# A change to a kernel

A Trainium2 kernel in Tile. Each change is traced through the code before it is run; then its result is given, and at the end why.

## The inputs

From the reference program:

~~~python
D_MODEL = 1024
BATCH = 1
SEQ = 256
DEPTH = 2
CTX_LEN = 256
GRID_W = 64
N_MIXERS = 2
D_FF = 4 * D_MODEL
S5_GROUP_CH = 16
S5_GROUPS = D_MODEL // S5_GROUP_CH
S5_STATE = 64
S5_DT_MIN = 1e-3
S5_DT_MAX = 1e-1
GDN_KEY_HEADS = 8
GDN_VALUE_HEADS = 16
GDN_HEAD_DIM = 128
GDN_QK_DIM = GDN_KEY_HEADS * GDN_HEAD_DIM
GDN_V_DIM = GDN_VALUE_HEADS * GDN_HEAD_DIM
GDN_CHUNK = 64
GDN_CONV = 5
GDN_IN_DIM = 2 * GDN_QK_DIM + 2 * GDN_V_DIM + 4 * GDN_VALUE_HEADS
N_S5_LAYERS = (DEPTH + 1) // 2
N_GDN_LAYERS = DEPTH // 2
NORM_EPS = 1e-6
kernel_name = 'hybrid_s5_gated_deltanet_dit'
~~~

The reference program's inputs, by name, type and shape:

~~~text
x: float32 [1, 256, 1024]
c: float32 [1, 1024]
ctx: float32 [1, 256, 1024]
c_ctx: float32 [1024]
ada_w: float32 [2, 1024, 6144]
ada_b: float32 [2, 6144]
norm1_w: float32 [2, 1024]
norm2_w: float32 [2, 1024]
mlp_w1: float32 [2, 1024, 4096]
mlp_w2: float32 [2, 4096, 1024]
s5_lam_re: float32 [1, 2, 64, 64]
s5_lam_im: float32 [1, 2, 64, 64]
s5_log_dt: float32 [1, 2, 64]
s5_b_re: float32 [1, 2, 64, 64, 16]
s5_b_im: float32 [1, 2, 64, 64, 16]
s5_c_re: float32 [1, 2, 64, 16, 64]
s5_c_im: float32 [1, 2, 64, 16, 64]
s5_d: float32 [1, 1024]
s5_w_glu: float32 [1, 1024, 2048]
gdn_w_in: float32 [1, 1024, 6208]
gdn_conv_w: float32 [1, 5, 4096]
gdn_a_log: float32 [1, 2, 16]
gdn_dt_bias: float32 [1, 2, 16]
gdn_onorm_w: float32 [1, 128]
gdn_w_out: float32 [1, 2048, 1024]
final_norm_w: float32 [1024]
~~~

## The kernel

This version passes the check below. Parts that the changes do not touch are left out, as marked.

~~~python
from contextlib import ExitStack
import numpy as np
import concourse.bass as bass
import concourse.tile as tile
from concourse import mybir
from concourse._compat import with_exitstack
F32 = mybir.dt.float32
F32R = mybir.dt.float32r
F16 = mybir.dt.float16
BF16 = mybir.dt.bfloat16
AF = mybir.ActivationFunctionType
OP = mybir.AluOpType
# ... lines 13 to 18 left out
        self.slots = {}
        self.slot = {}
# ... lines 21 to 150 left out
        self.gen, self.prio, self.after, self.eng = gen, prio, [a for a in after if a], eng
        self.end, self.ready, self.gate = None, 0.0, None
        self.held = False
def drive(clock, tasks, grain=0.25, until=None):
    live = [t for t in tasks if t.end is None]
    while live and not (until and all(t.end is not None for t in until)):
# ... lines 157 to 249 left out
    live = [[x[2] if len(x) > 2 else 0, x[1], x[0]] for x in gens]
    live = [[s * n, n, g] for s, n, g in live]
# ... lines 252 to 263 left out
class K:
    def __init__(self, ctx, tc, ins, outs):
        self.tc, self.nc, self.I, self.O = tc, Timed(tc), ins, outs
# ... lines 267 to 274 left out
        self.naux = 0
# ... lines 276 to 279 left out
    def bank(self, name, tag="bank", **kw):
        return self.ps.tile([128, 512], F32, name=name, tag=tag, **kw)
    def pin(self, ins):
        return self.tc.keep_in_program_order(ins)
# ... lines 284 to 316 left out
    def ada(self, l, b, pool):
        nc = self.nc
        acc = self.bank(f"ada{l}{b}", "ada", bufs=1)
# ... lines 320 to 342 left out
        tp = self.bank(f"adat{l}{b}", "aux", bufs=self.naux) if self.naux else self.bank(f"adat{l}{b}")
# ... lines 344 to 494 left out
    def s5_we(self, b):
# ... lines 496 to 498 left out
        eb = self.ebx[b] = self.bank("ebx", "hold", bufs=2)[:, 0:256].rearrange("p (k l d g) -> p k l d g", k=2, l=8, d=2)
# ... lines 500 to 516 left out
    def s5_in(self, b):
        nc = self.nc
        for d in range(2):
            Sin = []
            for q in range(2):
                yield from self.Sslots.take()
                tp = self.bank("sint")
# ... lines 524 to 533 left out
            xp = self.bank("xin")
# ... lines 535 to 571 left out
    def s5_k(self, p, late):
# ... lines 573 to 576 left out
        for e in range(2):
            b = 2 * p + e
            Vv, W0, C0 = self.Vt[b], self.W0[b], self.C0[b]
            sp = self.bank("strip")
# ... lines 581 to 603 left out
        for e in range(2):
            b = 2 * p + e
            yp = self.bank("yl")
# ... lines 607 to 642 left out
    def s5_u(self, pool):
# ... lines 644 to 653 left out
        mp = self.bank("mod5")
# ... lines 655 to 681 left out
    def s5_out(self, b, s):
# ... lines 683 to 689 left out
        yp = self.bank("yp", "hold", bufs=2)
# ... lines 691 to 743 left out
class K2(K):
    def wsplit(self, src, shape, eng):
        nc = self.nc
        raw = self.wraw.tile([128, 1024], F32, name="wraw", tag="wraw")
# ... lines 748 to 759 left out
    def gate_bcast(self, l, vec, streams, scale, gates, name, tag=None, pool=None):
        nc = self.nc
        b, h = divmod(vec, 2)
        row = (pool or gates).tile([128, 512], F32, name=name + "r", **(dict(tag="Hs" if pool is self.late else "hf", bufs=2) if pool else {}))
        nc.sync.dma_start(row, self.arow[l, b])
        out = {}
        for s in streams:
            sel = (C_SELX, C_SELC)[s]
            g = out[s] = gates.tile([128, 1024], F32, name=f"{name}{s}", **(dict(tag=name) if pool else {}))
            for jj in range(2):
                j = 2 * h + jj
                ps = self.bank("gb", tag or "aux", bufs=self.naux) if tag or self.naux else self.bank("gb")
                nc.tensor.matmul(ps, self.consts[32 * j:32 * j + 32, sel:sel + 128], row[32 * j:32 * j + 32], start=True, stop=True)
                nc.vector.tensor_scalar(g[:, jj * 512:jj * 512 + 512], ps, scale, None, op0=OP.mult)
        return out
# ... lines 775 to 785 left out
    def norm_tile(self, pool, xt, l, vec, sc, s, hh, hl, t):
# ... lines 787 to 794 left out
        for half in range(2):
            tp = self.bank("ntp", "aux", bufs=self.naux)
# ... lines 797 to 807 left out
            o = [h[:, t // 2, 4 * half:4 * half + 4, cs] for h in (hh, hl)]
# ... lines 809 to 813 left out
            raw = self.wraw.tile([128, 1024], F32, name="wraw", tag="wraw")
# ... lines 815 to 848 left out
    def glu(self, s, pool):
        nc = self.nc
        g1 = self.gate_bcast(0, 2, (1 - s,), 0.5, self.gl, "g1", pool=pool)[1 - s]
        yield
        for cg in range(4):
            ps = [self.bank("glu") for _ in range(2)]
# ... lines 855 to 876 left out
    def mlp(self, pool, hh, hl, xr, gate, order, done):
# ... lines 878 to 881 left out
        def second(g, h1):
            h1h, h1l = h1
            ws = self.stream.get(4)
            for t in order:
                for dh in range(2):
                    ps = self.bank("w2")
# ... lines 888 to 899 left out
        for g in range(8):
# ... lines 901 to 904 left out
            def first(ft, s):
                if ft not in banks:
                    banks[ft] = self.bank("w1")
                fs = slice(ft * 128, ft * 128 + 128)
                o = banks[ft] if s is None else banks[ft][:, 256 * s:256 * s + 256]
                for dt in range(8):
                    wh, wl = ws[dt // 2]
                    self.mm3(o, wh[:, dt % 2, fs], wl[:, dt % 2, fs], self.cols(hh, dt, s), self.cols(hl, dt, s), dt == 0, dt == 7)
# ... lines 913 to 930 left out
    def final(self, pool, xl):
# ... lines 932 to 936 left out
        for t in range(2):
            nc.scalar.activation(y[:, t], xl[t], AF.Square, accum_out=ss[:, t:t + 1])
        r = self.rpow(ss, 2, 1.0 / D)
        for t in range(2):
            nc.vector.scalar_tensor_tensor(y[:, t], xl[t], r[:, t:t + 1], fw, op0=OP.mult, op1=OP.mult)
            nc.sync.dma_start(self.O[t * 128:t * 128 + 128], y[:, t])
def s5_phase(ctx, k):
    nc = k.nc
    with ExitStack() as cs:
# ... lines 946 to 956 left out
        def ecs(b):
            p = k.bank("ecx")[:, 0:256]
# ... lines 959 to 969 left out
        VD = ()
        NV = 7
        we, ws, ins, V, Kk, outs = [], [], [], {}, {}, []
        k.early = E = k.pool(ce, "early", 1)
        k.ada_init(mid)
        lam = E.tile([128, 3, 64], F32, name="lam")
        nc.sync.dma_start(lam, k.I["lam"])
        nc.sync.dma_start(k.consts, k.I["consts"])
        ld = k.ada_load(0, 0, room)
        next(ld)
        k.sel = E.tile([128, 2, 320], F32, name="sel")
        nc.sync.dma_start(k.sel, k.I["sel"].rearrange("p a b c -> p a (b c)"))
        k.s5_wload(0)
        k.s5_vload(0, mid)
        nc.sync.dma_start(k.vecs, k.I["vecs"])
        s5d = mid.tile([128, 16], F32, name="s5d")
        nc.sync.dma_start(s5d, k.I["s5d"])
        for _ in range(3):
            next(ld)
        xg = k.s5_xn()
        for _ in range(8):
            next(xg)
        nc.gpsimd.memset(k.nsg[0:64], 1.0)
        nc.gpsimd.memset(k.nsg[64:128], -1.0)
        nc.gpsimd.tensor_tensor(k.dm, k.consts[:, C_MD:C_MD + 16].unsqueeze(1).to_broadcast([128, 16, 16]),
                                s5d.unsqueeze(2).to_broadcast([128, 16, 16]), op=OP.mult)
        k.s5_powers(lam)
        more = [(0, 1), (0, 2)]
        lds = T(seq(ld, *(k.ada_load(l, b) for l, b in more)), 0, [], "sync")
        a0 = T(k.ada(0, 0, mid), 0, [], "tensor")
        a1 = T(seq(*(k.ada(l, b, mid) for l, b in more)), 9, [a0], "tensor")
        xn = T(xg, 1, [], "vector")
        u = T(k.s5_u(mid), 2, [a0, xn], "vector")
        for b in range(8):
            we.append(T(k.s5_we(b), 2, we[-1:], "tensor"))
            ws.append(T(k.s5_w(b), 3, ws[-1:] + we[-1:], "vector"))
            ins.append(T(k.s5_in(b), 4, [ws[b], u] + ins[-2:-1], "tensor"))
        Ec = []
        for b in range(8):
            Ec.append(T(ecs(b), 1, Ec[-1:] + [V.get(b - 3)], "tensor"))
            if b >= NV:
                break
            V[b] = T(vgen(b), 5, [V.get(b - 1 - (b - 1 in VD)), Ec[b]], "gpsimd")
        k.Kslots = Slots(0)
        for p in range(NV // 2):
            Kk[p] = T(k.s5_k(p, mid), 7, [V[2 * p + 1], u, ws[2 * p + 1]], "tensor")
        rest = drive(k.clock, [lds, a0, a1, xn, u] + we + ws + ins + Ec + list(V.values()) + list(Kk.values()), until=ins + Ec)
        ce.close()
        k.late = k.pool(cs, "late", 1, reuse_waits="tile")
        k.yT = k.late.tile([128, 8, 512], F32, name="yT")
        k.ktp = k.pool(ck, "kt", 1, side="right", reuse_waits="tile")
        k.Kslots.free = NKT
        scan = [T(k.s5_scan(0, 31), 0, [], "vector"), T(k.s5_scan(31, 63), 0, [], "vector")]
        scan[0].after += ins
        scan[1].after = [scan[0]]
        for b in range(NV, 8):
            V[b] = T(vgen(b), 5, [V.get(b - 1 if b not in VD and b - 1 not in VD else b - 2), Ec[b]] if b not in VD else [Ec[b]], "vector" if b in VD else "gpsimd")
        for p in range(NV // 2, 4):
            Kk[p] = T(k.s5_k(p, mid), 2, [V[2 * p + 1]], "tensor")
        for b in range(8):
            outs.append(T(k.s5_out(b, 0), 1, [Kk[b // 2], scan[0]] + outs[-1:], "tensor"))
        rest = drive(k.clock, rest + scan + [V[b] for b in range(NV, 8)] + [Kk[p] for p in range(NV // 2, 4)] + outs,
                     until=outs + [a1, lds])
        ck.close()
        res = k.pool(ctx, "res", 1, side="right", reuse_waits="tile")
        xr = [res.tile([128, 1024], F32, name=f"xr{t}") for t in range(4)]
        for t in range(4):
            nc.sync.dma_start(xr[t], k.I["ctx" if t < 2 else "x"][t % 2 * 128:t % 2 * 128 + 128])
        cg = ctx.enter_context(ExitStack())
        k.glu_init(k.pool(cg, "glu", 1, side="right", reuse_waits="tile"), xr)
        blocks = [(k.I["w_glu"][cg, t], (2, 512)) for s in range(2) for cg in range(4) for t in range(4)]
        ld, sp = T(k.w_load(blocks), 0, [], "sync"), T(k.w_split(blocks), 0, [], "scalar")
        ys = [[], []]
        for b in range(8):
            ys[0].append(T(k.y_split(0, b), 0, [], "scalar"))
        for b in range(8):
            outs.append(T(k.s5_out(b, 1), 1, [Kk[b // 2], scan[1]] + outs[-1:], "tensor"))
            ys[1].append(T(k.y_split(1, b), 0, [outs[-1]], "scalar"))
        glu = T(k.glu(0, k.late), 4, [], "tensor")
        rest = drive(k.clock, rest + outs + ys[0] + ys[1] + [glu, ld, sp], until=ys[1] + [glu])
    return xr, cg, rest
NEG = -1e30
M_INC, M_U, M_A, M_ID, M_OFF, M_G, NCONST2 = 0, 128, 256, 896, 960, 1024, 1026
NPR, NT, NQK, NCH, NHI, NRB, LZ = 1, 2, 4, 3, 2, 3, 2
MS = (0, 1, 1, 0, 2, 3, 3, 2)
def host_consts2():
    c = np.zeros((128, NCONST2), np.float32)
    p = np.arange(128) % 64
    J, I = p[:, None], np.arange(64)[None, :]
    for d in range(2):
        c[:, M_INC + 64 * d:M_INC + 64 * d + 64] = np.where((I >= J, I <= J)[d], 0.0, NEG)
        a, b = (J, I) if d == 0 else (I, J)
        c[:, M_U + 64 * d:M_U + 64 * d + 64] = (I == J) | ((a % 2 == 0) & (b == a + 1))
        i, j = (J, I) if d == 0 else (I, J)
        for n, s in enumerate((2, 4, 8, 16, 32)):
            m = (i // (2 * s) == j // (2 * s)) & (i % (2 * s) >= s) & (j % (2 * s) < s)
            o = M_A + 64 * (5 * d + n)
            c[:, o:o + 64] = m | (I == J)
    c[:, M_ID:M_ID + 64] = I == J
    c[:, M_OFF:M_OFF + 64] = -1.0 * (I != J)
    r = np.arange(128)
    c[:, M_G] = np.where(r % 32 >= 16, 0.0, np.where(r < 64, -1.0, 1.0))
    c[:, M_G + 1] = (r % 32 < 16) & (r >= 64)
    return c
def host_layout2(i):
    out = host_weights(i)
    out["consts2"] = np.ascontiguousarray(host_consts2(), dtype=np.float32)
    return out
class K3(K2):
    def gdn_init(self, pool):
        nc, V, G = self.nc, self.nc.vector, self.nc.gpsimd
        P = self.g = pool
        c2 = self.c2 = P.tile([128, NCONST2], F32, name="c2")
        nc.sync.dma_start(c2, self.I["consts2"])
        self.cw = P.tile([128, 32, 5], F32, name="cw")
        nc.sync.dma_start(self.cw, self.I["conv"])
        self.onh = P.tile([128, 1], F32, name="on")
        nc.sync.dma_start(self.onh, self.I["onorm"])
        self.pp, self.npp = [], 0
        for n in range(2):
            t = P.tile([128, 524], F32, name=f"pp{n}")
            self.pin(G.memset(t, 0.0))
            self.pp.append(t)
        self.id16 = P.tile([128, 64], F16, name="id16")
        self.pin(G.tensor_copy(self.id16, c2[:, M_ID:M_ID + 64]))
        self.idm2 = P.tile([128, 128], F16, name="idm2")
        self.pin(G.tensor_scalar(self.idm2, self.ident, -2.0, None, op0=OP.mult))
        self.id1k = P.tile([128, 64], F32, name="id1k")
        self.pin(G.tensor_scalar(self.id1k, c2[:, M_ID:M_ID + 64], 1024.0, None, op0=OP.mult))
        V.tensor_scalar(self.cw, self.cw, 0.5, None, op0=OP.mult)
        V.tensor_scalar(self.onh, self.onh, 0.5, None, op0=OP.mult)
        self.nb, self.lo = [], []
        for n in range(2):
            for L, name in ((self.nb, "nb"), (self.lo, "lo")):
                L.append(P.tile([128, 8, 128], F16, name=f"{name}{n}"))
        self.cb = [self.bank(f"c{n}", f"c{n}", bufs=1) for n in range(NCH)]
        self.nhi, self.loeng = NHI, (G, V)
        self.wslot, self.hslot, self.wq = Slots(4), Slots(NHI), []
        self.pslot, self.cslot, self.fslot = Slots(NPR), Slots(2), Slots(2)
        self.oslot = [Slots(1) for _ in range(NCH)]
        self.v2 = []
        for x in range(NCH):
            self.v2.append([P.tile([128, 2, 128], F32, name=f"v2{x}{n}") for n in range(2)])
    def swapped(self, x, h, d, n):
        v = x[h, 1, d]
        ms = x.ap[1][0]
        return bass.AP(tensor=v.tensor, offset=v.offset, ap=[list(v.ap[0]), [2 * ms, 2], [-ms, 2], [1, n]])
    def gdn_gates(self, tmp, o):
        nc, V, G = self.nc, self.nc.vector, self.nc.gpsimd
        P, c2 = self.g, self.c2
        gc = tmp.tile([128, 2], F32, name="gc")
        nc.sync.dma_start(gc, self.I["gcol"])
        ps = o.pop("ps")
        room = iter(("ub0", "ub1", "ub0", "ub1", "ub0", "ub1", "N", "N"))
        def t():
            tag = next(room)
            return self.gw.tile([128, 512], F32, name="gt", tag=tag, bufs=2 if tag == "N" else NRB)
        gs, gm = c2[:, M_G:M_G + 1], c2[:, M_G + 1:M_G + 2]
        s, a, e = t(), t(), t()
        V.tensor_scalar(s, ps, gs, gc[:, 0:1], op0=OP.mult, op1=OP.add)
        self.pslot.give()
        V.scalar_tensor_tensor(a, s, -1.0, s, op0=OP.mult, op1=OP.max)
        nc.scalar.activation(e, a, AF.Exp, scale=-1.0)
        yield
        z, z2 = t(), t()
        q, r = a, t()
        V.tensor_scalar(z, e, 2.0, None, op0=OP.add)
        V.reciprocal(z, z)
        V.tensor_tensor(z, z, e, op=OP.mult)
        V.tensor_tensor(z2, z, z, op=OP.mult)
        yield
        V.tensor_scalar(r, z2, 2.0 / 15, None, op0=OP.mult)
        for k in (13, 11, 9, 7, 5, 3):
            V.scalar_tensor_tensor(r, r, 2.0 / k, z2, op0=OP.add, op1=OP.mult)
        yield
# ... lines 1145 to 1151 stand in the diff
        V.tensor_tensor(co, gs, ea, op=OP.subtract)
        lg = e
        V.tensor_scalar(lg, q, co, None, op0=OP.mult)
        GR = z2
        V.tensor_copy(GR[0:64], lg[0:64])
        m = z
        for d in range(2):
            r = slice(64 + 32 * d, 96 + 32 * d)
            G.memset(m[r], 1.0)
            G.memset(m[r, (0 if d == 0 else 63):512:64], 0.0)
            f = lambda x: x[r] if d == 0 else bass.AP(tensor=x.tensor, offset=x[r].offset + 511, ap=[list(x[r].ap[0]), [-1, 512]])
            V.tensor_tensor_scan(f(GR), f(m), f(lg), 0.0, op0=OP.mult, op1=OP.add)
        self.grd = self.dram.tile([2, 16, 512], F32, name="grd")
        for d in range(2):
            for h2 in range(2):
                r = 64 + 32 * d + h2
                dst = bass.AP(tensor=self.grd.tensor, offset=self.grd.offset + 8192 * d + 64 * h2, ap=[[1024, 8], [128, 8], [1, 64]])
                nc.sync.dma_start(dst, GR[r:r + 16:2].rearrange("p (c i) -> p c i", i=64))
        yield
        tp = self.tr("gtp")
        for b in range(4):
            nc.tensor.transpose(tp[:, b * 128:b * 128 + 128], GR[:, b * 128:b * 128 + 128], self.ident)
        lp = self.tr("glp")
        for k in range(8):
            for d in range(2):
                c = k if d == 0 else (3 - k if k < 4 else 11 - k)
                last = c * 64 + (63 if d == 0 else 0)
                o = k * 32 + d * 16
                nc.tensor.matmul(lp[:, o:o + 16], GR[64:128, last:last + 1].to_broadcast([64, 128]),
                                 self.ident[64:128, 64 + 32 * d:64 + 32 * d + 16], start=(k == 0 and d == 0), stop=(k == 7 and d == 1),
                                 skip_group_check=True)
        gt = t().rearrange("p (a b c d) -> p a b c d", a=4, b=2, c=2)
        V.tensor_copy(gt.rearrange("p a b c d -> p (a b c d)"), tp)
        gl = t()[:, 0:256].rearrange("p (a b c) -> p a b c", a=8, b=2)
        V.tensor_copy(gl.rearrange("p a b c -> p (a b c)"), lp[:, 0:256])
        self.gp = P.tile([128, 4, 2, 16], F32, name="gpn")
        V.tensor_tensor(self.gp, gt[:, :, 1, :, 0:16], gt[:, :, 0, :, 0:16], op=OP.subtract)
        self.egl = P.tile([128, 8, 2, 16], F32, name="egl")
        nc.scalar.activation(self.egl, gl, AF.Exp)
        gn = tmp.tile([128, 4, 2, 16], F32, name="gn")
        V.tensor_copy(gn, gt[:, :, 1, :, 0:16])
        self.egs = P.tile([128, 4, 2, 16], F32, name="egs")
        self.vsc = P.tile([128, 4, 2, 16], F32, name="vsc")
        pr = lambda x: x.rearrange("p (a b) h -> p a b h", a=2)
        glv = gl.rearrange("p (k e) d h -> p k e d h", e=2)
        for par in range(2):
            h = slice(64 * par, 64 * par + 64)
            for eo in range(2):
                d = eo ^ par
                src = lambda x: self.swapped(x, h, 1, 16) if d else pr(x[h, :, 0])
                V.tensor_copy(pr(self.egs[h, :, eo]), src(gn))
                V.tensor_tensor(pr(self.vsc[h, :, eo]), pr(glv[h, :, eo, d]), src(self.gp), op=OP.subtract)
        nc.scalar.activation(self.egs, self.egs, AF.Exp)
        nc.scalar.activation(self.vsc, self.vsc, AF.Exp)
        self.egs = self.egs.rearrange("p a b h -> p (a b) h")
        self.neg = P.tile([128, 8, 16], F32, name="neg")
        G.tensor_scalar(self.neg, self.egs, -1.0, None, op0=OP.mult)
        self.vsc = self.vsc.rearrange("p a b h -> p (a b) h")
        yield
    def gdn_proj(self, streams, out):
        while not self.wq:
            yield HOLD
        wh, wl = self.wq.pop(0)
        yield from self.pslot.take()
        ps = self.bank("proj", "pr", bufs=NPR)
        for n, s in enumerate(streams):
            o = ps if s is None else ps[:, 256 * s:256 * s + 256] if len(streams) > 1 else ps[:, 0:256]
            for dt in range(8):
                self.mm3(o, wh[:, dt], wl[:, dt], self.cols(self.hh, dt, s), self.cols(self.hl, dt, s), dt == 0, dt == 7)
                if dt == 7 and n == len(streams) - 1:
                    self.hslot.give()
                if dt % 2:
                    yield
        out["ps"] = ps
    def conv_silu(self, st, ct, lat_only, out):
        nc, V = self.nc, self.nc.vector
        yield from self.cslot.take()
        ps = st.pop("ps")
        pp = self.pp[self.npp % 2]
        self.npp += 1
# ... lines 1232 to 1237 left out
        if not lat_only:
            nc.scalar.copy(pp[:, 2:258], ps[:, 0:256])
        nc.scalar.copy(latv(pp), seg(ps[:, 0:256] if lat_only else ps[:, 256:512]))
        self.pslot.give()
        a, b = (260 if lat_only else 2), 522
        nc.scalar.activation(acc[:, a:b], pp[:, a:b], AF.Identity, scale=w(2))
        yield
        for k in (0, 1, 3, 4):
            V.scalar_tensor_tensor(acc[:, a:b], pp[:, a + k - 2:b + k - 2], w(k), acc[:, a:b], op0=OP.mult, op1=OP.add)
# ... lines 1247 to 1257 left out
    def tr(self, name):
        return self.bank(name, "t", bufs=NT)
    def post_qk(self, p, q, st, ps):
# ... lines 1261 to 1269 left out
        tp = self.tr("kp")
        for b in range(nb):
            nc.tensor.transpose(tp[:, b * 128:b * 128 + 128], fc[:, b * 128:b * 128 + 128], self.ident)
        kn = st[name + "n"] = W.tile([128, nb, 128], F32, name=name + "n", bufs=1 if q else NQK)
# ... lines 1274 to 1290 left out
        tp = self.tr("kTp")
        for b in range(nb):
            nc.tensor.transpose(self.placed(tp[:, b // 2 * 256:b // 2 * 256 + 256], b % 2), kn[:, b], self.ident)
        kt = st[name + "t"] = W.tile([128, 2 * nb, 64], F32, name=name + "t", bufs=NQK)
        nc.scalar.copy(kt.rearrange("p a b -> p (a b)"), tp[:, 0:nb * 128])
        yield
    def prep_kk(self, p, st):
# ... lines 1298 to 1300 left out
        kk = self.tr("kk")
# ... lines 1302 to 1314 left out
    def post_v(self, p, h2, st, ps):
# ... lines 1316 to 1320 left out
        vs = st["vs", h2] = W.tile([128, 4, 128], F32, name=f"vs{h2}", bufs=NRB)
        t = self.tr("vt")
# ... lines 1323 to 1336 left out
    def gdn_t(self, p, d, st):
        nc, V, G = self.nc, self.nc.vector, self.nc.gpsimd
        W, c2 = self.gw, self.c2
        tb = lambda name: self.bank(name, f"t{d}", bufs=1)
# ... lines 1341 to 1352 left out
        nc.scalar.activation(X, X, AF.Exp)
# ... lines 1354 to 1358 left out
        ibd = st["ibd", d] = W.tile([128, 2, 2, 64], F32, name=f"ibd{d}", bufs=NRB)
# ... lines 1360 to 1410 left out
        u = W.tile([128, 512], F32, name=f"ub{d}", bufs=NRB)
# ... lines 1412 to 1414 left out
    def gdn_chain(self, p, h2, st):
# ... lines 1416 to 1418 left out
        x = (2 * p + h2) % NCH
# ... lines 1420 to 1426 left out
        for n in range(8):
            cs = (n, 3 - n if n < 4 else 11 - n)
            rows = [slice(64 * (c % 2), 64 * (c % 2) + 64) for c in cs]
            ms, lat = MS[n], n >= 4
            if S is None:
                r0 = vs[:, ms]
            else:
                for d in range(2):
                    mm(ks[rows[d]], kt[:, cs[d]], S[:, d])
                r0 = new("r0", [128, 128])
                V.scalar_tensor_tensor(r0, ks, col(self.neg, n), vs[:, ms], op0=OP.mult, op1=OP.add)
                if lat:
                    for d in range(2):
                        mm(qs[rows[d]], qt[:, cs[d] - 4], S[:, d])
                yield
            for d in range(2):
                mm(vp[rows[d]], st["ub", d][rows[d], cs[d] // 2, h2], r0[rows[d]])
            if n < 7:
                v2 = self.v2[x][n % 2]
                for d in range(2):
                    nc.scalar.activation(v2[rows[d], d], vp[rows[d]], AF.Identity, scale=self.vsc[rows[d], n, hd:hd + 1])
            if n == 4:
                yield from self.oslot[x].take()
                oacc = st["o", h2] = new("oa", [128, 2, 128])
            if lat:
                oa = oacc[:, ms - 2]
                if n < 6:
                    nc.scalar.activation(oa, qs, AF.Identity, scale=col(self.egs, n))
                else:
                    V.scalar_tensor_tensor(oa, qs, col(self.egs, n), oa, op0=OP.mult, op1=OP.add)
                vn = new("vn", [128, 128])
                nc.scalar.copy(vn, vp)
            yield
            if n < 7:
                mm(kv, kn[:, ms], v2.rearrange("p d e -> p (d e)"))
                Sn = new("S", [128, 2, 128], 2)
                if S is None:
                    nc.scalar.copy(Sn.rearrange("p d e -> p (d e)"), kv)
                else:
                    for d in range(2):
                        V.scalar_tensor_tensor(Sn[:, d], S[:, d], self.egl[:, n, d, hd:hd + 1], kv[:, 128 * d:128 * d + 128],
                                               op0=OP.mult, op1=OP.add)
                S = Sn
                yield
            if lat:
                for d in range(2):
                    mm(op[rows[d]], st["ibd", d][rows[d], cs[d] // 2 - 2, h2], vn[rows[d]])
                V.tensor_tensor(oa, oa, op, op=OP.add)
                yield
    def gdn_read(self, p, st):
        nc, V = self.nc, self.nc.vector
        W = self.gw
        oss = W.tile([128, 2, 2], F32, name="oss")
        on = W.tile([128, 2, 2, 128], F32, name="onb", bufs=1)
        for h2 in range(2):
            for m in range(2):
                nc.scalar.activation(on[:, h2, m], st["o", h2][:, m], AF.Square, accum_out=oss[:, h2, m:m + 1])
        yield
        orr = self.rpow(oss.rearrange("p a b -> p (a b)"), 4, 1.0 / 128)
        yield
        for h2 in range(2):
            for m in range(2):
                nc.scalar.activation(on[:, h2, m], st["o", h2][:, m], AF.Identity, scale=orr[:, 2 * h2 + m:2 * h2 + m + 1])
            self.oslot[(2 * p + h2) % NCH].give()
        yield
        t = self.tr("ot")
        for m in range(2):
            for h2 in range(2):
                nc.tensor.transpose(self.placed(t[:, 256 * h2:256 * h2 + 256], m), on[:, h2, m], self.ident)
        for h2 in range(2):
            yo = W.tile([128, 256], F32, name="yo", bufs=1)
            V.scalar_tensor_tensor(yo, t[:, 256 * h2:256 * h2 + 256], self.onh, st["zs", h2], op0=OP.mult, op1=OP.mult)
            nc.sync.dma_start(self.od[2 * p + h2], yo)
        yield
    def placed(self, v, m):
        return bass.AP(tensor=v.tensor, offset=v.offset + 128 * m, ap=[list(v.ap[0]), [64 * (2 * (m ^ 1) + 1 - 2 * m), 2], [1, 64]])
    def gdn_out(self, h, rd):
        nc = self.nc
        yield from self.fslot.take()
        while not self.wq:
# ... lines 1507 to 1513 stand in the diff
        oh, ol = [self.gw.tile([128, 256], F32R, name=n, tag=t) for n, t in (("oh", "cacc"), ("ol", "cth"))]
        nc.scalar.copy(oh, o)
        nc.gpsimd.tensor_tensor(ol, o, oh.bitcast(F32), op=OP.subtract)
        yield
        for t in range(2):
            sl = slice(t * 128, t * 128 + 128)
            for dh in range(2):
                self.mm3(self.wo[2 * t + dh], oh[:, sl], ol[:, sl], wh[:, dh], wl[:, dh], h == 0, h == 15)
            if t:
                self.fslot.give()
                self.hslot.give()
            yield
    def gdn_result(self, pool, xl, gate):
        nc = self.nc
        for t in range(2):
            for dh in range(2):
                cs = slice(dh * 512, dh * 512 + 512)
                m = pool.tile([128, 512], F32, name="wom", bufs=2)
                nc.vector.tensor_tensor(m, self.wo[2 * t + dh], gate[:, cs], op=OP.mult)
                (nc.gpsimd if dh else nc.vector).tensor_tensor(xl[t][:, cs], xl[t][:, cs], m, op=OP.add)
    def gdn_zero(self):
        for t in self.nb + self.lo + [t for v in self.v2 for t in v]:
            self.pin(self.nc.gpsimd.memset(t, 0.0))
            yield
    def gdn_phase(self, tmp):
        full, lat = (None,), (1,)
        I, T = self.I, Task
        st, blocks, pj, tasks, o = [dict() for _ in range(8)], [], [], [], {}
        ago = lambda L, n: L[-n] if len(L) >= n else []
        tt, ch, rd, zz, fl, qq = [], [], [], [], [], []
        def proj(src, cols, prio, out):
            blocks.append((src, (8, 128)))
            pj.append(T(self.gdn_proj(cols, out), prio, pj[-1:], "tensor"))
            tasks.append(pj[-1])
            return pj[-1]
        def queries(p):
            x = {}
            j = proj(I["w_in"][p], lat, 4, x)
            qq.append(T(self.post_qk(p, 1, st[p], x), 3, [j] + ago(ch, NQK), "scalar"))
            tasks.append(qq[-1])
        def gates(p):
            zz.append([])
            for h2 in range(2):
                x = {}
                j = proj(I["w_in"][8 + 2 * p + h2], lat, 4, x)
                zz[p].append(T(self.post_z(p, h2, st[p], x), 3, [j] + ago(rd, 2), "scalar"))
            tasks.extend(zz[p])
        def read(p):
# ... lines 1562 to 1568 stand in the diff
        def alone():
            self.loeng = (self.nc.gpsimd,) * 2
            yield
# ... lines 1572 to 1577 stand in the diff
            k = T(self.post_qk(p, 0, st[p], x), 3, [j] + ago(ch, NQK), "scalar")
            if p > 1:
                queries(p)
            kk = T(self.prep_kk(p, st[p]), 3, [k, qq[p]] + ago(tt, 2), "tensor")
            v = []
            for h2 in range(2):
                x = {}
                j = proj(I["w_in"][32 + 2 * p + h2], full, 4, x)
                v.append(T(self.post_v(p, h2, st[p], x), 3, [j] + ago(ch, NRB), "scalar"))
            tt.append([T(self.gdn_t(p, d, st[p]), 1, [g, zero, kk] + ago(tt, 1)[d:d + 1] + ago(ch, NRB), "gpsimd") for d in range(2)])
            for h2 in range(2):
                fl.append(T(self.gdn_chain(p, h2, st[p]), 0, tt[p] + [v[h2]] + ([fl[-NCH]] if len(fl) >= NCH else []), "tensor"))
            ch.append(fl[-2:])
            tasks += [k, kk] + v + tt[p] + ch[p]
            if p >= LZ:
                if p > LZ:
                    gates(p - LZ)
                read(p - LZ)
        for p in range(8 - LZ, 8):
            gates(p)
            read(p)
        if "w_out" in I:
            blocks += [(I["w_out"][h], (2, 512)) for h in range(16)]
            wo = [pj[-1]]
            for h in range(16):
                wo.append(T(self.gdn_out(h, rd[h // 2]), 5, wo[-1:] + rd[h // 2] + tt[7], "tensor"))
            tasks += wo[1:]
        tasks += [T(self.w_load(blocks), 0, [], "sync"), T(self.w_split(blocks), 3, [], "scalar")]
        self.clock.base = max(self.clock.base, self.clock.tc.cur_priority + 1)
        drive(self.clock, tasks)
_CHIP = ["x", "ctx", "cc", "ada_w", "ada_b", "vecs", "lam", "bc", "s5d", "sel", "consts", "w_glu", "w1", "w2", "w_in", "w_gate",
         "gcol", "conv", "onorm", "w_out", "fnorm", "consts2"]
@with_exitstack
def tile_backbone(ctx, tc, *args):
    ins = dict(zip(_CHIP, args[:-1]))
    k = K3(ctx, tc, ins, args[-1])
    nc = k.nc
    I = ins
    xd = k.dram.tile([2, 128, 1024], F32, name="xd")
    k.wraw = k.pool(ctx, "wraw", 4, side="right")
    c0 = ctx.enter_context(ExitStack())
    xr, cg, rest = s5_phase(c0, k)
    k.stream = Stream(k, nc.vector)
    cp = ctx.enter_context(ExitStack())
    k.ps = cp.enter_context(k.tc.tile_pool(name="ps0", bufs=5, space=bass.MemoryType.PSUM, reuse_waits="tile"))
    k.naux = 2
    new = lambda c, name, bufs=1: k.pool(c, name, bufs, reuse_waits="tile")
    hp = new(ctx, "hp")
    hh, hl = hp.tile([128, 2, 8, 256], F32R, name="hh"), hp.tile([128, 2, 8, 256], F32R, name="hl")
    with ExitStack() as c2:
        wr = new(c2, "wr", 7)
        np_ = new(c2, "nrm")
        for g in range(9):
            k.stream.todo += [(I["w1"][0, g, t], (2, 512)) for t in range(4) if g < 8]
            k.stream.todo += [(I["w2"][0, g - 1, t], (1, 1024)) for t in range(4) if g > 0]
        sc = k.mod_cols(0, 4, 2)
        def norm(t):
            k.norm_tile(np_, xr[t], 0, 3, sc, 1 - t // 2, hh, hl, t)
            yield
        glu = Task(k.glu(1, np_), 4, [], "tensor")
        drive(k.clock, rest + [glu] + [Task(norm(t), 1, [glu] if t > 1 else [], "vector") for t in range(4)])
        cg.close()
        k.wr, k.nlo = wr, 7
        p = new(c2, "mlp")
        g2 = k.gate_bcast(0, 5, (1, 0), 1.0, p, "g2")
        k.filler = (x for b in range(3) for x in k.ada_steps(1, b, np_))
        sc1 = []
        def after(t):
            if not sc1:
                sc1.append(k.mod_cols(1, 1, 1))
            if t >= 2:
                nc.sync.dma_start(xd[t - 2], xr[t])
            k.norm_tile(np_, xr[t], 1, 0, sc1[0], 1 - t // 2, hh, hl, t)
        k.mlp(p, hh, hl, xr, [g2[1], g2[1], g2[0], g2[0]], (2, 3, 0, 1), after)
    c0.close()
    cp.close()
# ... lines 1654 to 1660 stand in the diff
        k.gdn_init(new(c2, "gp"))
        k.gw = new(c2, "gw", 2)
        k.gdn_phase(new(c2, "gt"))
    with ExitStack() as c2:
        k.wr, k.nlo = new(c2, "wr2", 8), 8
        p = new(c2, "res1")
        xl = [p.tile([128, 1024], F32, name=f"xl{t}") for t in range(2)]
        for t in range(2):
            nc.sync.dma_start(xl[t], xd[t])
        with ExitStack() as c4:
# ... lines 1671 to 1676 stand in the diff
        for t in range(2):
            k.norm_tile(np_, xl[t], 1, 3, sc, 0, hh, hl, t)
        pp = new(c2, "mlp1")
        for g in range(9):
            k.stream.todo += [(I["w1"][1, g, t], (2, 512)) for t in range(4) if g < 8]
            k.stream.todo += [(I["w2"][1, g - 1, t], (1, 1024)) for t in range(4) if g > 0]
        g4 = k.gate_bcast(1, 5, (0,), 1.0, pp, "g4")
        k.mlp(pp, hh, hl, xl, [g4[0], g4[0]], (0, 1), lambda t: None)
        k.final(p, xl)
_OUTS = [((1, 256, 1024), 'float32')]
def kernel(**inputs):
    import concourse.bacc as _bacc
    from concourse.bass_utils import run_bass_kernel_spmd as _run
    nc = _bacc.Bacc("TRN2", target_bir_lowering=False, num_devices=1)
    lay = host_layout(inputs)
    lay.update(host_layout2(inputs))
    arrays, args = {}, []
    for name in _CHIP:
        a = lay[name]
        arrays[f"in_{name}_dram"] = a
        args.append(nc.dram_tensor(f"in_{name}_dram", a.shape, mybir.dt.from_np(a.dtype), kind="ExternalInput").ap())
    args.append(nc.dram_tensor("out_0_dram", _OUTS[0][0], F32, kind="ExternalOutput").ap().rearrange("b s d -> (b s) d"))
    with tile.TileContext(nc, schedule_with_timeline_sim=True) as tc:
        tile_backbone(tc, *args)
    r = _run(nc, [arrays], core_ids=[0])
    return np.asarray(r.results[0]["out_0_dram"]).reshape(_OUTS[0][0])
~~~

## The check

Each version is built for the chip and then run in the instruction-level simulator with its race detector on. The run must end, and the outputs must be finite and agree with the reference within bounds. A version can fail by a data race, a semaphore race, a deadlock, NaN or inf, wrong values, a read of memory that it has not written, or a refusal by the build. The simulator fills memory that was never written with NaN and refuses most reads of bytes that still belong to an earlier tile. Tile gives a tile its slot at its first write; tiles of one tag take their slots in the order in which the code first writes them, while other ready work may be reordered; a deadlock over slots is found when the kernel is built.

## Change 1, to the kernel above

~~~diff
--- before.py
+++ after.py
@@ -1145,7 +1145,7 @@
         V.scalar_tensor_tensor(q, r, 2.0, z, op0=OP.add, op1=OP.mult)
         V.scalar_tensor_tensor(q, s, 0.0, q, op0=OP.max, op1=OP.add)
         ea = tmp.tile([128, 1], F32, name="ea")
-        nc.scalar.activation(ea, gc[:, 1:2], AF.Exp)
+        self.pin(nc.scalar.activation(ea, gc[:, 1:2], AF.Exp))
         co = tmp.tile([128, 1], F32, name="co")
         V.tensor_scalar(ea, ea, 1.0, None, op0=OP.add)
         V.tensor_tensor(ea, ea, gm, op=OP.mult)
@@ -1507,7 +1507,7 @@
             yield HOLD
         wh, wl = self.wq.pop(0)
         if h == 0:
-            self.wo = [self.tr("wo"), self.bank("wo", "t0", bufs=1), self.bank("wo", "t1", bufs=1), self.bank("wo", "pr", bufs=NPR)]
+            self.wo = [self.tr("wo") if NT > 1 else self.bank("wo", "pr", bufs=NPR), self.bank("wo", "t0", bufs=1), self.bank("wo", "t1", bufs=1), self.bank("wo", "pr", bufs=NPR)]
         o = self.gw.tile([128, 256], F32, name="of", tag="fc")
         nc.sync.dma_start(o, self.od[h])
         yield
@@ -1562,7 +1562,6 @@
             rd.append([T(self.gdn_read(p, st[p]), 2, ch[p] + zz[p], "gpsimd")])
             tasks.extend(rd[p])
         queries(0)
-        gates(0)
         queries(1)
         j = proj(I["w_gate"], (1, 0), 0, o)
         g = T(self.gdn_gates(tmp, o), 0, [j], "vector")
@@ -1572,6 +1571,7 @@
         tasks.append(T(alone(), 0, [j], "gpsimd"))
         zero = T(self.gdn_zero(), 3, [j], "gpsimd")
         tasks += [g, zero]
+        gates(0)
         for p in range(8):
             x = {}
             j = proj(I["w_in"][24 + p], full, 4, x)
@@ -1654,7 +1654,7 @@
     cp = ctx.enter_context(ExitStack())
     k.ps = cp.enter_context(k.tc.tile_pool(name="ps1", bufs=1, space=bass.MemoryType.PSUM, reuse_waits="tile"))
     k.filler = iter(())
-    k.hh, k.hl = hh, hl
+    k.hh, k.hl, k.naux = hh, hl, NT
     k.od = k.dram.tile([16, 128, 256], F32, name="od")
     with ExitStack() as c2:
         k.wr = new(c2, "wr")
@@ -1671,6 +1671,7 @@
             pp = new(c4, "wout")
             k.gdn_result(pp, xl, k.gate_bcast(1, 2, (0,), 1.0, pp, "g3", "t")[0])
         cp.close()
+        k.naux = 2
         k.ps = c2.enter_context(k.tc.tile_pool(name="ps2", bufs=6, space=bass.MemoryType.PSUM, reuse_waits="tile"))
         np_ = new(c2, "nrm1")
         sc = k.mod_cols(1, 4, 3)
~~~

### Trace

1. The diff, hunk by hunk.
- `gdn_gates`: the Exp that writes `ea` (`[128, 1]` F32, pool `tmp`) from `gc[:, 1:2]` is wrapped in `self.pin(...)`.
- `gdn_out`: the first entry of `self.wo` becomes a conditional on `NT > 1` (PSUM tags "t", "pr").
- `gdn_phase`, two hunks: `gates(0)` moves from between `queries(0)` and `queries(1)` to after the `w_gate` projection and `tasks += [g, zero]`. It touches `blocks`, `pj`, `zz`, `pslot`, `wq`.
- `tile_backbone`: `k.naux = NT` before the delta-net phase, and `k.naux = 2` after `cp.close()`.

2. The constants first. `NPR, NT, NQK, NCH, NHI, NRB, LZ = 1, 2, 4, 3, 2, 3, 2` gives NT = 2 at module level, so it is visible both in the class and in `tile_backbone`. The conditional picks `self.tr("wo")`, the same tile as before, and the "pr" arm, which would ask for two live tiles with one buffer, is never evaluated.

3. Does `naux` change any buffer count? It was set by `k.naux = 2` at pool "ps0" and no printed line changes it afterwards. It becomes 2, then 2 again. `gate_bcast(..., "g3", "t")` takes `bufs=self.naux` = 2, matching `tr` with `bufs=NT` = 2. At that point `wo[0]` holds one "t" slot and the "gb" tiles rotate through the other. PSUM still holds t(2), t0, t1, pr, c0, c1, c2 = 8 banks of 2 KiB. These hunks alter nothing emitted.

4. Does the moved call keep weights matched to their consumers? `proj` appends to `blocks` and chains `pj` in the same call. Old order: q0, z0, z1, q1, w_gate, k0. New order: q0, q1, w_gate, z0, z1, k0. `w_load(blocks)` and `w_split(blocks)` are created at the end from the finished list, and each `gdn_proj` does `self.wq.pop(0)` in the chained order, so the third block split is `w_gate` and the third pop is its projection. The match holds through z1 and on to k0.

5. Are names captured properly? `alone` and `zero` take `[j]` before `gates(0)` runs, and `j` and `x` inside `gates` are local. `zz.append([])` followed by `zz[p]` needs calls in order of p: p=0 now; p=3 calls `gates(1)`; p=7 calls `gates(5)`; the tail calls 6 and 7. `read(0)` is first called in the p=2 trip, when `zz[0]` has both post_z tasks. No read meets a missing list.

6. Can the one "pr" bank lock up? `Slots(NPR)` is 1. The `w_gate` projection takes it; `gdn_gates` depends only on that projection, reads `ps` in `V.tensor_scalar(s, ps, gs, ...)` and calls `self.pslot.give()` before its first `yield`. Only then does z0's projection pass `pslot.take()`. `g` does not depend on z0, so no cycle exists. The two `hslot` units are returned at `dt == 7` of each projection's last stream. `post_z`'s body is left out, but it still receives the same `ps` and its `[j] + ago(rd, 2)` still has an empty second part at this point.

7. Does z0 now touch something that `zero` or `alone` changes? `gdn_zero` clears `nb`, `lo` and `v2`; the projection's printed operands are `wh`, `wl`, `hh`, `hl` and `ps`. `alone` only sets `loeng` to GpSimd for both entries; later k projections already run under it. Data written for `gdn_read` remains `st["zs", h2]`, ordered by the `ch[p] + zz[p]` task list and by Tile's tracking.

8. The pin. Is there an instruction to pass, and can program order block it? `gdn_init` already pins results of the same timed wrapper, on GpSimd; `activation` on ScalarE is the same call shape. Its input `gc` comes from a DMA issued earlier in the same generator, before any yield. `ea` has no earlier user shown. Its consumer `V.tensor_scalar(ea, ea, 1.0, ...)` follows in code. ScalarE runs its queue as strict FIFO per the Trainium skill's TensorE page, so a fixed place matters if an earlier ScalarE instruction needs a slot freed by a later one.

9. Testing that: `gdn_gates` allocates eight scratch tiles (ub0 three, ub1 three, N two), equal to `bufs`, and `gdn_t`, which shares `ub0` and `ub1`, waits on `g`. The earlier ScalarE work includes q0/q1 post-processing and weight splitting; some of their lines are left out, but nothing printed makes them wait on `ea` or on a later ScalarE instruction.

10. Forecast. The `self.wo` and `naux` hunks are value-neutral, the move preserves FIFO matching, and arithmetic is unchanged. The riskiest new access is z0's write of the "pr" bank after the gates' read, closed by `self.pslot.give()` after `V.tensor_scalar(s, ps, ...)` and Tile's dependency on the bank. A small doubt remains about the pin's placement and slots in the build. A pass is expected.

Verdict before the run: it passes the check (chance of passing: 84 in 100).

### Result

The version passed the check.

## Why change 1 passed

A near version deadlocked:

~~~text
DeadlockException: Deadlock detected!
Tile ot_15854 (needed by I-15855, InstMatmult from kernel.py::125) is waiting for a slot of tag 't' of pool 'ps1' (bufs=1); all of that tag's slots are held by wo_15471.
Tile wraw_16287 (needed by I-16288, InstDMACopy from kernel.py::125) is waiting for a slot of tag 'wraw' (without tag= or offset=, a tile's tag is its name) of pool 'wraw' (bufs=4); all of that tag's slots are held by wraw_16230, wraw_16236, wraw_16242, wraw_16248.
If the tiles on a line above must be live at the same time, raise bufs= for their tag or give some of them another tag.
  line 1700, in kernel: with tile.TileContext(nc, schedule_with_timeline_sim=True) as tc:
~~~

From that version to this one:

~~~diff
--- before.py
+++ after.py
@@ -1051,5 +1051,5 @@
 NEG = -1e30
 M_INC, M_U, M_A, M_ID, M_OFF, M_G, NCONST2 = 0, 128, 256, 896, 960, 1024, 1026
-NPR, NT, NQK, NCH, NHI, NRB, LZ = 2, 1, 4, 3, 2, 3, 2
+NPR, NT, NQK, NCH, NHI, NRB, LZ = 1, 2, 4, 3, 2, 3, 2
 MS = (0, 1, 1, 0, 2, 3, 3, 2)
 def host_consts2():
@@ -1508,5 +1508,5 @@
         wh, wl = self.wq.pop(0)
         if h == 0:
-            self.wo = [self.tr("wo"), self.bank("wo", "t0", bufs=1), self.bank("wo", "t1", bufs=1), self.bank("wo", "pr", bufs=NPR)]
+            self.wo = [self.tr("wo") if NT > 1 else self.bank("wo", "pr", bufs=NPR), self.bank("wo", "t0", bufs=1), self.bank("wo", "t1", bufs=1), self.bank("wo", "pr", bufs=NPR)]
         o = self.gw.tile([128, 256], F32, name="of", tag="fc")
         nc.sync.dma_start(o, self.od[h])
@@ -1563,4 +1563,5 @@
             tasks.extend(rd[p])
         queries(0)
+        queries(1)
         j = proj(I["w_gate"], (1, 0), 0, o)
         g = T(self.gdn_gates(tmp, o), 0, [j], "vector")
@@ -1571,11 +1572,10 @@
         zero = T(self.gdn_zero(), 3, [j], "gpsimd")
         tasks += [g, zero]
+        gates(0)
         for p in range(8):
             x = {}
             j = proj(I["w_in"][24 + p], full, 4, x)
             k = T(self.post_qk(p, 0, st[p], x), 3, [j] + ago(ch, NQK), "scalar")
-            if p == 0:
-                gates(0)
-            else:
+            if p > 1:
                 queries(p)
             kk = T(self.prep_kk(p, st[p]), 3, [k, qq[p]] + ago(tt, 2), "tensor")
@@ -1655,5 +1655,5 @@
     k.ps = cp.enter_context(k.tc.tile_pool(name="ps1", bufs=1, space=bass.MemoryType.PSUM, reuse_waits="tile"))
     k.filler = iter(())
-    k.hh, k.hl, k.naux = hh, hl, 2
+    k.hh, k.hl, k.naux = hh, hl, NT
     k.od = k.dram.tile([16, 128, 256], F32, name="od")
     with ExitStack() as c2:
@@ -1670,5 +1670,5 @@
         with ExitStack() as c4:
             pp = new(c4, "wout")
-            k.gdn_result(pp, xl, k.gate_bcast(1, 2, (0,), 1.0, pp, "g3", "t" if NT > 1 else "pr")[0])
+            k.gdn_result(pp, xl, k.gate_bcast(1, 2, (0,), 1.0, pp, "g3", "t")[0])
         cp.close()
         k.naux = 2
~~~

The place most easily broken is PSUM tag "t". `self.wo` is first written by `gdn_out` at `h == 0` and stays live until `gdn_result`. That task waits on `rd[0]`, `tt[7]` and the last projection, so `gdn_read` of later pairs may still need `t = self.tr("ot")`.

In the near version `NT` is 1. `self.tr("wo")` then holds the only slot, and the message says so: `ot_15854` waits on tag 't' (bufs=1), held by `wo_15471`. The pair number of that `ot` is not printed. The `wraw` line is likely a consequence.

In this version `NT` is 2, and the conditional in `self.wo` keeps `self.tr("wo")`. One bank is held and one still rotates for `ot`. The price is `NPR` = 1, which is safe for `wo` because `wo = [pj[-1]]` puts it after every projection. The total is t 2, t0, t1, pr, c0, c1, c2: 8 banks.

The rule, that a tile waits while live tiles hold all its tag's slots, comes from the message.

The moved `gates(0)` is safe because weights and projections share one order, and `gdn_gates` calls `self.pslot.give()` before its first `yield`.

The trace in hindsight. Step 6 decides the moved call: the single "pr" slot is given back before z0's projection takes it. Step 4's recount also holds: `w_gate` is third in both the block list and the pops. Step 3's eight banks and step 9's eight scratch tiles recount correctly.

The trace saw that the conditional leaves `wo[0]` on "t", but never asked whether a later `gdn_read` still needs that tag; that is the risk the near version shows. Steps 6, 7 and 9 leaned on left-out lines of `post_z`, `post_qk` and the weight split. The pass settles the doubt about the pin's placement and slots in the build; a chip run is not run.

To carry over. When a change touches a tag's buffer count or a long-lived tile in that tag, check that a slot remains for every later tile of the tag written before the long-lived one is released.
